# A change to a kernel

A Trainium2 kernel in raw Bass. Each change is traced through the code before it is run; then its result is given, and at the end why.

## The inputs

From the reference program:

~~~python
D_MODEL = 1024
BATCH = 1
SEQ = 256
DEPTH = 2
N_A_LAYERS = DEPTH // 2
N_B_LAYERS = DEPTH - N_A_LAYERS
RET_HEADS = 4
RET_QK_DIM = D_MODEL // RET_HEADS
RET_V_DIM = 2 * RET_QK_DIM
RET_CHUNK = 128
RET_THETA = 10000.0
RET_IN_WIDTH = 2 * RET_HEADS * RET_QK_DIM + 2 * RET_HEADS * RET_V_DIM
DIFF_HEADS = 8
DIFF_HEAD_DIM = D_MODEL // (2 * DIFF_HEADS)
DIFF_V_DIM = 2 * DIFF_HEAD_DIM
ROPE_THETA = 500000.0
ROPE_DIM = DIFF_HEAD_DIM // 4
Q_BLOCK = 128
PEER_HEADS = 8
PEER_N_KEYS = 128
PEER_N_EXPERTS = PEER_N_KEYS * PEER_N_KEYS
PEER_KEY_DIM = 256
PEER_TOPK = 16
PEER_CHUNK = 128
DN_ALPHA = (2 * DEPTH) ** 0.25
DN_BETA = (8 * DEPTH) ** -0.25
LN_EPS = 1e-5
DEPTH_2 = 1
CHUNK = 64
D_A = D_MODEL // 2
N_A = 64
H_A = D_A // N_A
LORA_W = max(32, int(round(1.8 * D_A ** 0.5 / 32)) * 32)
LORA_A = max(32, int(round(1.8 * D_A ** 0.5 / 32)) * 32)
LORA_G = max(32, int(round(0.6 * D_A ** 0.8 / 32)) * 32)
LNX_EPS = 64e-5
D_B = D_MODEL // 2
HD_B = 64
def setup_inputs(seed=0):
    out = dict(first_inputs(seed))
    for name, value in second_inputs(seed + 1).items():
        if name != "x":
            out[name + "_2"] = value
    return out
def setup_inputs(seed=0):
    import zlib
    import numpy as np
    out = dict(_drawn_inputs(seed))
    spreads = {}
    factors = {'diff_subln_g': 6.605,
     'rwkv_w_up_2': 8.0,
     'rwkv_a0_2': 5.395,
     'rwkv_k_k_2': 4.751,
     'rwkv_k_a_2': 3.59,
     'rwkv_lnx_g_2': 4.011,
     'rwkv_lnx_b_2': 8.0,
     'fox_q_norm_2': 7.01,
     'fox_k_norm_2': 7.829,
     'ffn2_norm_2': 3.04}
    for name, (base, spread) in spreads.items():
        noise = np.random.default_rng([zlib.crc32(name.encode()), seed]).standard_normal(out[name].shape)
        drawn = base * np.exp(spread * noise) if base else spread * noise
        out[name] = __import__('jax').numpy.asarray(drawn.astype(out[name].dtype))
    for name, factor in factors.items():
        out[name] = (out[name] * factor).astype(out[name].dtype)
    return out
~~~

## The kernel

This version passes the check below. Parts that the changes do not touch are left out, as marked.

~~~python
import math
from contextlib import ExitStack
import numpy as np
import concourse.bass as bass
from concourse import mybir
F32 = mybir.dt.float32
U32 = mybir.dt.uint32
FR = mybir.dt.float32r
ALU = mybir.AluOpType
ACT = mybir.ActivationFunctionType
AX = mybir.AxisListType.X
T = 256
DM = 1024
UNIT = 1024
NR = 4
NH = 3
ALPHA = 4.0 ** 0.25
LN_EPS = 1e-5
LNX_EPS = 64e-5
RMS_EPS = 1e-6
NEG = -1e30
ACT_ONEHOTS = 3
LAM_INIT = 0.8 - 0.6 * math.exp(-0.3)
COLS = {}
# ... lines 25 to 29 left out
NCOL = _n
CON = {}
_n = 0
for _name, _w in (("ident", 128), ("iota", 128), ("causal", 256), ("dcos", 16), ("dsin", 16), ("mhalf", 8),
                  ("bdones", 128), ("eye2", 64)):
    CON[_name] = _n
    _n += _w
NCON = _n
RT = 512 + 512 + 4 * 384
MK = 64 * 9
class Queue:
    def __init__(self, sem, chain):
        self.sem, self.chain = sem, chain
        self.n = 0
        self.ops = []
        self.free = False
    def put(self, fn, waits, sig=True):
        waits = list(waits)
        if self.chain and self.n and not self.free:
            waits.append((self.sem, self.n))
        if sig:
            self.n += 1
        self.ops.append((waits, fn, self.sem if sig else None))
        return (self.sem, self.n)
    def emit(self, eng):
        seen = {}
        for waits, fn, sem in self.ops:
            for s, v in waits:
                if seen.get(s.name, 0) < v:
                    seen[s.name] = v
                    eng.wait_ge(s, v)
            ins = fn(eng)
            if sem is not None:
                ins.then_inc(sem, 1)
class Elem(Queue):
    def tt(self, out, a, b, op, *w):
        return self.put(lambda e: e.tensor_tensor(out, a, b, op), w)
    def ts(self, out, a, s1, s2, op0, op1, *w):
        if s2 is None:
            return self.put(lambda e: e.tensor_scalar(out, a, s1, None, op0), w)
        return self.put(lambda e: e.tensor_scalar(out, a, s1, s2, op0, op1), w)
    def stt(self, out, a, s, b, op0, op1, *w):
        return self.put(lambda e: e.scalar_tensor_tensor(out=out, in0=a, scalar=s, in1=b, op0=op0, op1=op1), w)
    def copy(self, out, a, *w):
        return self.put(lambda e: e.tensor_copy(out, a), w)
    def set(self, out, v, *w):
        return self.put(lambda e: e.memset(out, v), w)
    def red(self, out, a, op, *w):
        return self.put(lambda e: e.tensor_reduce(out, a, AX, op), w)
    def recip(self, out, a, *w):
        return self.put(lambda e: e.reciprocal(out, a), w)
    def bn(self, out, a, *w):
        return self.put(lambda e: e.bn_stats(out, a), w)
    def bna(self, out, a, *w):
        return self.put(lambda e: e.bn_aggr(out, a), w)
    def max8(self, out, a, *w):
        return self.put(lambda e: e.max(out, a), w)
    def idx8(self, out, m, a, *w):
        return self.put(lambda e: e.max_index(out, m, a), w)
    def rep8(self, out, m, a, *w):
        return self.put(lambda e: e.match_replace(out, m, a, -3e38), w)
    def scan(self, out, a, b, *w):
        return self.put(lambda e: e.tensor_tensor_scan(out, a, b, 0.0, ALU.mult, ALU.add), w)
class Scalar(Queue):
    def act(self, out, a, f, *w, bias=0.0, scale=1.0, acc=None):
        if acc is None:
            return self.put(lambda e: e.activation(out, a, f, bias=bias, scale=scale), w)
        return self.put(lambda e: e.activation(out, a, f, bias=bias, scale=scale, accum_out=acc), w)
    def copy(self, out, a, *w):
        return self.put(lambda e: e.activation(out, a, ACT.Copy), w)
class Tensor(Queue):
    def mark(self):
        return (self.sem, self.n)
    def mm(self, out, l, r, start, stop, *w, sig=False):
        return self.put(lambda e: e.matmul(out, l, r, start=start, stop=stop), w, sig)
    def tr(self, out, a, ident, *w, sig=False):
        return self.put(lambda e: e.transpose(out, a, ident), w, sig)
class Bank:
    def __init__(self, t):
        self.ap = t[:, :]
        self.free = ()
def b3(ap, shape, at):
    return ap.unsqueeze(at).broadcast_to(shape)
def program(nc, A, out, stop=99):
    ctx = ExitStack()
    with ctx:
        def sb(name, n):
            return ctx.enter_context(nc.sbuf_tensor(name, [128, n], F32))
        def sem(name):
            return ctx.enter_context(nc.semaphore(name))
        def both(name, n):
            at = -(-nc.sbuf_base // 32) * 32
            t = sb(name, n)
            return t, nc.alloc_sbuf_tensor_at(name + "_r", [128, n], FR, offset=at)
        def sbr(name, n):
            return ctx.enter_context(nc.sbuf_tensor(name, [128, n], FR))
        W, WF = both("W", 32768)
# ... lines 127 to 134 left out
        small = sb("small", 128)
        selT = sb("selT", 768)
        nselt = sb("nsel", 256)
        nsel = nselt[:, :]
        oht, ohr = both("oht", 2048)
        xT = xTr[:, :].rearrange("p (c t) -> p c t", c=8)
        x = xt[:, :].rearrange("p (a d) -> p a d", a=2)
        banks = [Bank(ctx.enter_context(nc.psum_tensor(f"ps{i}", [128, 512], F32))) for i in range(8)]
        PE = Tensor(sem("s_pe"), False)
        DV = Elem(sem("s_dve"), True)
        PL = Elem(sem("s_pool"), True)
        AC = Scalar(sem("s_act"), True)
        def C(name, w=None):
            o = CON[name]
            return con[:, o:o + (w or {"ident": 128, "iota": 128, "causal": 256, "dcos": 16, "dsin": 16,
                                       "mhalf": 8, "bdones": 128, "eye2": 64}[name])]
        ident = C("ident")
        def pc(name, i=0, rows=slice(0, 128)):
            return col[rows, COLS[name] + i:COLS[name] + i + 1]
        top = [0]
        def alloc(n, at=None):
            if at is not None:
                top[0] = at
            o = top[0]
            top[0] += n
            assert top[0] <= 32768, top[0]
            return W[:, o:o + n]
        def parts(chunks):
            o = top[0]
            alloc(chunks * 512)
            return WF[:, o:o + chunks * 512].rearrange("p (c t) -> p c t", c=chunks)
        nb = [0]
        pool = [list(range(8))]
        def bank():
            b = banks[pool[0][nb[0] % len(pool[0])]]
            nb[0] += 1
            return b
        def weave(parts):
            parts = [[g, list(p), 0] for g, p in parts]
            whole, at = pool[0], nb[0]
            while parts:
                for q in list(parts):
                    pool[0], nb[0] = q[1], q[2]
                    if next(q[0], "end") == "end":
                        parts.remove(q)
                    q[2] = nb[0]
            pool[0], nb[0] = whole, at
# ... lines 182 to 184 left out
        def load(pairs, *w):
            s = load_sems[nl[0]]
            nl[0] += 1
            for i, (o, a) in enumerate(pairs):
                def go(e, o=o, a=a):
                    e.dma_start(o, a).then_inc(s, 16)
                PL.ops.append((list(w) if i == 0 else [], go, None))
            return (s, 16 * len(pairs))
        sem_ring = [sem(f"s_w{i}") for i in range(NR)]
        tiles = []
        released = []
        plan = []
        sub = [DV]
        done = {}
        used = {}
        def as32(ap):
            return ap.bitcast(F32)
        def arrive(i):
            return (sem_ring[i % NR], 16 * (i // NR + 1))
        def split(i):
            if i in done or i >= len(plan) or plan[i][1]:
                return
            n = sum(not raw for _, raw in plan[:i]) % NH
            r, h, l = ring[i % NR][:, :], hi[n][:, :], lo[n][:, :]
            t = AC.copy(h, r, arrive(i), *([used[n]] if n in used else []))
            q = sub[0]
            t = q.tt(l, r, as32(h), ALU.subtract, t)
            released[i] = t
            done[i] = (n, t)
# ... lines 214 to 227 left out
        def to_T(src, nchunk, dst, waits):
            toks = []
            for c in range(0, nchunk, 2):
                b = bank()
                k = 0
                for j in range(2):
                    for tt in range(2):
                        t = PE.tr(b.ap[:, j * 256 + tt * 128:j * 256 + tt * 128 + 128], src(tt, c + j), ident,
                                  *(list(waits) + list(b.free) if k == 0 else []), sig=k == 3)
                        k += 1
# ... lines 238 to 242 left out
        def to_parts(src, nchunk, dst, waits, gain=None):
            for c in range(0, nchunk, 2):
                b = bank()
                k = 0
                for j in range(2):
                    for tt in range(2):
                        t = PE.tr(b.ap[:, j * 256 + tt * 128:j * 256 + tt * 128 + 128], src(tt, c + j), ident,
                                  *(list(waits) + list(b.free) if k == 0 else []), sig=k == 3)
                        k += 1
                pv = b.ap.rearrange("p (j t) -> p j t", j=2)
                if gain is None:
                    e = AC.copy(dst[:, c:c + 2, 0:256], pv, t)
                    e = DV.tt(dst[:, c:c + 2, 256:512], pv, as32(dst[:, c:c + 2, 0:256]), ALU.subtract, e)
                else:
                    for j in range(2):
                        e = AC.act(dst[:, c + j, 0:256], pv[:, j, :], ACT.Identity, t, scale=pc(gain, c + j))
                    for j in range(2):
                        e = DV.stt(dst[:, c + j, 256:512], pv[:, j, :], pc(gain, c + j),
                                   as32(dst[:, c + j, 0:256]), ALU.mult, ALU.subtract, e)
                b.free = (e,)
            return [e]
        def mat_t(src, waits):
            n, (h, l), arr = take(src)
            b = bank()
            for k in range(8):
                PE.mm(b.ap, h[:, k * 128:k * 128 + 128], xT[:, k, :], k == 0, False,
                      *((arr, *waits, *b.free) if k == 0 else ()))
                tok = PE.mm(b.ap[:, 0:256], l[:, k * 128:k * 128 + 128], xT[:, k, 0:256], False, k == 7, sig=k == 7)
            used[n] = tok
            return b, tok
        HS = [oht[:, 0:256], oht[:, 256:512]]
# ... lines 274 to 276 left out
        def halves(out, b, tok, *w):
            u = hn[0] % 2
            hn[0] += 1
            t = AC.copy(hs[u], b.ap[:, 256:512], tok, *hs_used[u])
            t = DV.tt(out, b.ap[:, 0:256], hs[u], ALU.add, t, *w)
            hs_used[u] = (t,)
            b.free = (t,)
            return t
        def mat_n(srcs, waits):
            bs = [bank(), bank()]
            for q, src in enumerate(srcs):
                n, (h, l), arr = take(src)
# ... lines 289 to 301 left out
        def mat_out(srcs, lhs, waits, prep=None):
            bs = [bank() for _ in range(4)]
            n_ = len(srcs)
            pt = prep(0) if prep else None
# ... lines 306 to 330 left out
        def rsqrt(outp, inp, n, scale, eps, *w):
            t = DV.ts(outp, inp, scale, eps, ALU.mult, ALU.add, *w)
            mh = C("mhalf", 1)
            shp = list(outp.shape)
            return PL.tt(outp, outp, mh.broadcast_to(shp) if len(shp) == 2 else b3(mh, shp, 1), ALU.pow, t)
        def layer_norm(bs, tok, gbtok):
            for tt in range(2):
# ... lines 338 to 345 left out
            for tt in range(2):
                DV.ts(x[:, tt, :], x[:, tt, :], rs_mv[:, tt, 0:1], rs_r[:, tt:tt + 1], ALU.subtract, ALU.mult, t)
                DV.tt(x[:, tt, :], x[:, tt, :], gbt[:, 0:1024], ALU.mult, gbtok)
                t = DV.tt(x[:, tt, :], x[:, tt, :], gbt[:, 1024:2048], ALU.add)
            return t
        def rms(xs, xtok):
            for tt in range(2):
                t = AC.act(xs[:, tt, :], x[:, tt, :], ACT.Square, xtok, acc=rs_s[:, tt:tt + 1])
            t = rsqrt(rs_r, rs_s, 2, 1.0 / DM, RMS_EPS, t)
            for tt in range(2):
                t = DV.ts(xs[:, tt, :], x[:, tt, :], rs_r[:, tt:tt + 1], None, ALU.mult, None, t)
            return t
        def gb_load(i, *w):
            return load([(gbt[:, 0:1024], prow(2 * i, 1024)), (gbt[:, 1024:2048], prow(2 * i + 1, 1024))], *w)
        def prow(r, n):
            return A["prow"][r:r + 1, 0:n].broadcast_to([128, n])
        def flow():
# ... lines 363 to 366 left out
            def retention(xtok):
                CS, SC = tabs[:, 0:512], tabs[:, 512:1024]
# ... lines 369 to 378 left out
                ptok = None
                for h in range(4):
                    for z in range(2):
                        for j in range(2):
                            b, t = mat_t(A["ret_qk"][(h * 2 + z) * 2 + j], xtok)
                            halves(xq[z][:, j * 256:j * 256 + 256], b, t)
                        DV.tt(m1, xq[z], CS, ALU.mult, ldr)
                        DV.tt(m2, xq[z], SC, ALU.mult)
                        DV.tt(qk[z][:, 0:256], m1[:, 0:256], m1[:, 256:512], ALU.subtract)
                        qt = DV.tt(qk[z][:, 256:512], m2[:, 0:256], m2[:, 256:512], ALU.add)
                    bs, t = mat_n([A["ret_vg"][h * 8 + j] for j in range(4)], xtok)
                    for tt in range(2):
                        vt = AC.copy(v[tt], bs[tt].ap, t)
                        bs[tt].free = (vt,)
                    b = bank()
                    q, k = qk
                    for c in range(2):
                        PE.mm(b.ap[:, 0:256], k[:, c * 256:c * 256 + 128], q[:, c * 256:c * 256 + 256], c == 0, c == 1,
                              *((qt, *b.free) if c == 0 else ()))
                    for c in range(2):
                        t = PE.mm(b.ap[:, 256:384], k[:, c * 256 + 128:c * 256 + 256], q[:, c * 256 + 128:c * 256 + 256],
                                  c == 0, c == 1, sig=c == 1)
                    st_t = DV.tt(sT, b.ap[:, 0:384], masks[:, h, :], ALU.mult, t)
                    b.free = (st_t,)
                    bs, t = mat_n([A["ret_vg"][h * 8 + 4 + j] for j in range(4)], xtok)
                    for tt in range(2):
                        gt = AC.act(sg[tt], bs[tt].ap, ACT.Silu, t, *([ptok] if ptok else []))
                        bs[tt].free = (gt,)
                    ys = [bank(), bank()]
                    PE.mm(ys[0].ap, sT[:, 0:128], v[0], True, True, st_t, vt, *ys[0].free)
                    PE.mm(ys[1].ap, sT[:, 128:256], v[0], True, False, *ys[1].free)
                    t = PE.mm(ys[1].ap, sT[:, 256:384], v[1], False, True, sig=True)
                    for tt in range(2):
                        DV.bn(st[:, tt * 6:tt * 6 + 6], ys[tt].ap, t)
                        DV.bna(mv[:, tt * 2:tt * 2 + 2], st[:, tt * 6:tt * 6 + 6])
                    mvv = mv.rearrange("p (a s) -> p a s", a=2)
                    r = rsqrt(rr, mvv[:, :, 1], 2, 1.0, LN_EPS)
                    for tt in range(2):
                        d = DV.ts(yn[tt], ys[tt].ap, mv[:, tt * 2:tt * 2 + 1], rr[:, tt:tt + 1], ALU.subtract, ALU.mult, r)
                        ys[tt].free = (d,)
                        ptok = DV.tt(yn[tt], yn[tt], sg[tt], ALU.mult, gt)
                    if h == 3:
                        gbtok = gb_load(0, gt)
                    yt = to_parts(lambda tt, c: yn[tt][:, c * 128:c * 128 + 128], 4, ygT[:, h * 4:h * 4 + 4, :], [ptok])
                bs, t = mat_out([A["ret_out"][i] for i in range(16)], lambda k: ygT[:, k, :], yt)
                return layer_norm(bs, t, gbtok)
            xn = retention(xtok)
            def peer_flow(l, xn, gbi):
                xtok = to_parts(lambda tt, c: x[:, tt, c * 128:c * 128 + 128], 8, xT, [xn])
                Wv = W[:, :].rearrange("p (a t) -> p a t", t=256)
                A0 = 64
                qT = alloc(4096, A0 * 256).rearrange("p (c t) -> p c t", c=16)
                sc = [alloc(2048) for _ in range(2)]
                scw = alloc(2048)
                cand = alloc(2048)
                cw = alloc(256)
                s16 = alloc(256)
                i16f = alloc(256)
                topv, ev = alloc(128), alloc(128)
                jf = [alloc(128) for _ in range(2)]
                ssum, rinv = alloc(8), alloc(8)
                picks = [[alloc(128) for _ in range(3)] for _ in range(2)]
                i16u, posu, ju = alloc(256).bitcast(U32), alloc(128).bitcast(U32), alloc(128).bitcast(U32)
                for i in range(16):
                    b, t = mat_t(A["peer_q"][l * 16 + i], xtok)
                    qt = halves(qT[:, i, :], b, t)
                kt = [take(A["peer_k"][l * 2 + j], True) for j in range(2)]
                for tt in range(2):
                    for g in range(4):
                        b = bank()
                        for j in range(4):
                            hp = g * 4 + j
                            at = (hp % 8) * 128
                            t = PE.mm(b.ap[:, j * 128:j * 128 + 128], qT[:, hp, tt * 128:tt * 128 + 128],
                                      kt[hp // 8][1][:, at:at + 128], True, True,
                                      *((qt, kt[hp // 8][2], *b.free) if j == 0 else ()), sig=j == 3)
                        e = AC.copy(sc[tt][:, g * 512:g * 512 + 512], b.ap, t)
                        b.free = (e,)
                for i, _, _ in kt:
                    released[i] = t
                sctok = e
                ut = [oht[:, 512:768], oht[:, 768:1024]]
                utt = [(), ()]
                late = []
                def u_unit(i):
                    b, t = mat_t(A["peer_u"][l * 128 + i], xtok)
                    t = halves(ut[i % 2], b, t, *utt[i % 2])
                    e = gelu()
                    late.append((i, t))
                    return e
                def gelu():
                    e = None
                    if late:
                        i, t = late.pop()
                        e = AC.act(Wv[:, i, :], ut[i % 2], ACT.Gelu_apprx_tanh, t)
                        utt[i % 2] = (e,)
                    return e
                res = {}
                def topk():
                    for tt in range(2):
                        s = sc[tt].rearrange("p (c n) -> p c n", c=16)
                        sw = scw.rearrange("p (c n) -> p c n", c=16)
                        for c in range(16):
                            o = c * 16
                            DV.max8(s16[:, o:o + 8], s[:, c, :], sctok)
                            DV.idx8(i16u[:, o:o + 8], s16[:, o:o + 8], s[:, c, :])
                            DV.rep8(sw[:, c, :], s16[:, o:o + 8], s[:, c, :])
                            yield
                            DV.max8(s16[:, o + 8:o + 16], sw[:, c, :])
                            DV.idx8(i16u[:, o + 8:o + 16], s16[:, o + 8:o + 16], sw[:, c, :])
                            yield
                        DV.copy(i16f, i16u)
                        yield
                        sv = s16.rearrange("p (h z n) -> p h z n", h=8, z=2)
                        iv = i16f.rearrange("p (h z n) -> p h z n", h=8, z=2)
                        c4 = cand.rearrange("p (h i j) -> p h i j", h=8, i=16)
                        for h in range(8):
                            DV.tt(c4[:, h], b3(sv[:, h, 0, :], [128, 16, 16], 2), b3(sv[:, h, 1, :], [128, 16, 16], 1), ALU.add)
                            if h % 2:
                                yield
                        for h in range(8):
                            ch = cand[:, h * 256:h * 256 + 256]
                            o = h * 16
                            DV.max8(topv[:, o:o + 8], ch)
                            DV.idx8(posu[:, o:o + 8], topv[:, o:o + 8], ch)
                            DV.rep8(cw, topv[:, o:o + 8], ch)
                            yield
                            DV.max8(topv[:, o + 8:o + 16], cw)
                            DV.idx8(posu[:, o + 8:o + 16], topv[:, o + 8:o + 16], cw)
                            yield
                        tv = topv.rearrange("p (h k) -> p h k", h=8)
                        e3 = ev.rearrange("p (h k) -> p h k", h=8)
                        t = DV.tt(e3, tv, tv[:, :, 0:1].broadcast_to([128, 8, 16]), ALU.subtract)
                        t = AC.act(ev, ev, ACT.Exp, t)
                        yield
                        DV.red(ssum, e3, ALU.add, t)
                        DV.recip(rinv, ssum)
                        DV.tt(picks[tt][2].rearrange("p (h k) -> p h k", h=8), e3, b3(rinv, [128, 8, 16], 2), ALU.mult)
                        for z in range(2):
                            if z == 0:
                                DV.ts(ju, posu, 4, None, ALU.logical_shift_right, None)
                            else:
                                DV.ts(ju, posu, 15, None, ALU.bitwise_and, None)
                            DV.copy(jf[z], ju)
                            yield
                            eq = cand.rearrange("p (k j) -> p k j", j=16)
                            DV.tt(eq, b3(jf[z], [128, 128, 16], 2), b3(C("iota")[:, 0:16], [128, 128, 16], 1), ALU.is_equal)
                            yield
                            for h in range(8):
                                eh = eq[:, h * 16:h * 16 + 16, :]
                                DV.tt(eh, eh, b3(iv[:, h, z, :], [128, 16, 16], 1), ALU.mult)
                                if h % 2:
                                    yield
                            res["topk"] = DV.red(picks[tt][z], eq, ALU.add)
                            yield
                steps = topk()
                for i in range(64):
                    for _ in range(3):
                        next(steps, None)
                    u_unit(i)
                assert next(steps, "end") == "end"
                sv3 = selT[:, :].rearrange("p (z t) -> p z t", z=3)
                for tt in range(2):
                    b = bank()
                    for z in range(3):
                        t = PE.tr(b.ap[:, z * 128:z * 128 + 128], picks[tt][z], ident,
                                  *((res["topk"], *b.free) if z == 0 else ()), sig=z == 2)
                    DV.copy(sv3[:, :, tt * 128:tt * 128 + 128],
                            b.ap[:, 0:384].rearrange("p (z t) -> p z t", z=3), t)
                    selt = DV.ts(nsel[:, tt * 128:tt * 128 + 128], b.ap[:, 0:128], -1.0, None, ALU.mult, None)
                    b.free = (selt,)
                for i in range(64, 128):
                    u_unit(i)
                e = gelu()
                oh = [z[:, q * 1024:q * 1024 + 1024].rearrange("p (s z n) -> p s z n", s=4, z=2)
                      for z in (oht[:, :], xTt[:, :]) for q in range(2)]
                iota = C("iota")
                DV.free = True
                oused = [(e, PE.mark())] * 4
                prods = {}
                for g in range(64 + 2):
                    if g < 64:
                        p = g % 4
                        for s in range(4):
                            tk = g * 4 + s
                            tb = DV.ts(oh[p][:, s, 1, :], iota, sv3[:, 1, tk:tk + 1], sv3[:, 2, tk:tk + 1],
                                       ALU.is_equal, ALU.mult, selt, *oused[p])
                            if s < ACT_ONEHOTS:
                                ta = AC.act(oh[p][:, s, 0, :], iota, ACT.Abs, selt, *oused[p], bias=nsel[:, tk:tk + 1])
                                ta = AC.act(oh[p][:, s, 0, :], oh[p][:, s, 0, :], ACT.Relu, bias=1.0, scale=-1.0)
                            else:
                                tb = DV.ts(oh[p][:, s, 0, :], iota, sv3[:, 0, tk:tk + 1], None, ALU.is_equal, None)
                        b = bank()
                        for s in range(4):
                            t = PE.mm(b.ap[:, s * 128:s * 128 + 128], oh[p][:, s, 1, :], oh[p][:, s, 0, :], True, True,
                                      *((ta, tb, *b.free) if s == 0 else ()), sig=s == 3)
                        oused[p] = (t,)
                        prods[g] = (b, t)
                    if g >= 2:
                        b, t = prods[g - 2]
                        wg = Wv[:, :, (g - 2) * 4:(g - 2) * 4 + 4]
                        gt = DV.tt(wg, wg, b.ap.rearrange("p (s a) -> p a s", s=4), ALU.mult, t, e)
                        b.free = (gt,)
                gbtok = gb_load(gbi, prods[63][1])
                ohp = ohr[:, :].rearrange("p (s t) -> p s t", s=4)
                prep_used.clear()
                AC.free = True
                def prep(k):
                    v = ohp[:, k % 4, :]
                    t = AC.copy(v[:, 0:256], Wv[:, k, :], gt, *([prep_used[k % 4]] if k >= 4 else [prods[63][1]]))
                    return DV.tt(v[:, 256:512], Wv[:, k, :], as32(v[:, 0:256]), ALU.subtract, t)
                bs, t = mat_out([A["peer_v"][l * 128 + i] for i in range(128)], lambda k: ohp[:, k % 4, :], [gt], prep)
                DV.free = False
                AC.free = False
                return layer_norm(bs, t, gbtok)
            if stop > 1:
                xn = peer_flow(0, xn, 1)
            def softmax(b, kw, mask, s, p, mx, ss, t, *w):
                bv = b.ap.rearrange("p (m k) -> p m k", m=2)[:, :, 0:kw]
                d = DV.tt(s[:, :, 0:kw], bv, b3(mask, [128, 2, kw], 1), ALU.add, t, *w)
                b.free = (d,)
                DV.red(mx, s[:, :, 0:kw], ALU.max)
                d = DV.ts(mx, mx, -0.125, None, ALU.mult, None)
                for m in range(2):
                    a = AC.act(p[:, m, 0:kw], s[:, m, 0:kw], ACT.Exp, d, bias=mx[:, m:m + 1], scale=0.125,
                               acc=ss[:, m:m + 1])
                return a
            def diff(xn, gbi):
                lamt = alloc(256, 0)
                lp = alloc(128)
                ls = alloc(8)
                sub = alloc(128)
                lt = load([(lamt, prow(12, 256)), (sub, prow(11, 128))], xn)
                xtok = to_parts(lambda tt, c: x[:, tt, c * 128:c * 128 + 128], 8, xT, [xn])
                lv = lamt.rearrange("p (a b n) -> p a b n", a=2, b=2)
                DV.tt(lp.rearrange("p (a n) -> p a n", a=2), lv[:, :, 0, :], lv[:, :, 1, :], ALU.mult, lt)
                d = DV.red(ls[:, 0:2], lp.rearrange("p (a n) -> p a n", a=2), ALU.add)
                a = AC.act(ls[:, 2:4], ls[:, 0:2], ACT.Exp, d)
                DV.tt(ls[:, 4:5], ls[:, 3:4], ls[:, 2:3], ALU.subtract, a)
                nlam_t = DV.ts(ls[:, 5:6], ls[:, 4:5], -LAM_INIT, None, ALU.add, None)
                nlam = ls[:, 5:6]
                nat = [alloc(2048).rearrange("p (a d) -> p a d", a=2) for _ in range(3)]
# ... lines 621 to 650 left out
                def heads(tt, h0, ob):
# ... lines 652 to 657 left out
                    for h in range(h0, h0 + 4):
                        b = bank()
                        t = PE.mm(b.ap[:, 0:kw], qT[0:64, h, tt * 128:tt * 128 + 128], kT[0:64, h, 0:kw], True, True,
                                  *qkt, *b.free, sig=True)
# ... lines 662 to 667 left out
                        DV.tt(ss[:, 3:4], ss[:, 3:4], nlam, ALU.mult)
                        DV.ts(at[:, 0:kw], p[:, 0, 0:kw], ss[:, 2:3], None, ALU.mult, None, *trt)
                        d = DV.stt(at[:, 0:kw], p[:, 1, 0:kw], ss[:, 3:4], at[:, 0:kw], ALU.mult, ALU.add)
                        b = bank()
                        for kb in range(tt + 1):
                            t = PE.tr(b.ap[:, kb * 128:kb * 128 + 128], at[:, kb * 128:kb * 128 + 128], ident,
                                      *((d, *b.free) if kb == 0 else ()), sig=kb == tt)
                        trt = (t,)
# ... lines 676 to 689 left out
                for tt in range(2):
                    ov = o[:, tt, :].rearrange("p (h d) -> p h d", h=8)
                    DV.tt(sq[:, tt, :], o[:, tt, :], o[:, tt, :], ALU.mult, oc)
                    DV.red(rr[:, tt, :], sq[:, tt, :].rearrange("p (h d) -> p h d", h=8), ALU.add)
                    t = rsqrt(rr[:, tt, :], rr[:, tt, :], 8, 1.0 / 128, LN_EPS)
                    DV.tt(ov, ov, b3(rr[:, tt, :], [128, 8, 128], 2), ALU.mult, t)
                    t = DV.stt(ov, ov, 1.0 - LAM_INIT, b3(sub, [128, 8, 128], 1), ALU.mult, ALU.mult)
                oT = parts(8)
                tk = to_parts(lambda tt, c: o[:, tt, c * 128:c * 128 + 128], 8, oT, [t])
# ... lines 699 to 711 left out
                def cut(i, d):
                    a = AC.copy(hid[:, i, 0:256], t2[i % 2], d)
                    return DV.tt(hid[:, i, 256:512], t2[i % 2], as32(hid[:, i, 0:256]), ALU.subtract, a)
# ... lines 715 to 735 left out
            def mixer(xn):
# ... lines 737 to 739 left out
                BD = [alloc(2048, 0 if i == 0 else None).rearrange("p (u n) -> p u n", u=16) for i in range(5)]
                bon, gT, eL = alloc(1024), alloc(1024), alloc(1024)
                base = top[0]
                P = alloc(14 * 256).rearrange("p (c t) -> p c t", c=14)
                U = [alloc(514).rearrange("p (c t) -> p c t", c=2) for _ in range(2)]
# ... lines 745 to 749 left out
                FOX = 32768 - 3072
                assert top[0] <= FOX
                fnat.append(alloc(1024, FOX).rearrange("p (a d) -> p a d", a=2))
                fqT = alloc(1024).rearrange("p (c t) -> p c t", c=4)
                fkT = alloc(1024).rearrange("p (c t) -> p c t", c=4)
                mkp = eL[:, 0:MK]
                hs[:] = [tmp[:, 512:768], tmp[:, 768:1024]]
                nrm, wf = selT[:, 0:128], selT[:, 128:192]
                fz = [oht[0:8, 1536:1792], oht[0:8, 1792:2048], selT[0:8, 192:448], selT[0:8, 448:704]]
                c4 = lambda z: z.rearrange("p (c t) -> p c t", c=4)
                ldu = load([(upt[0:64, :], A["wup"]), (gpt[0:96, :], A["gup"])])
                fl = load([(nrm[:, 0:64], prow(9, 64)), (nrm[:, 64:128], prow(10, 64)), (wf, A["in_f"])])
                for i in range(5):
                    zt = PL.set(BD[i], 0.0, *xtok)
                for i in range(2):
                    zu = DV.set(U[i][:, :, 0:1], 0.0, *xtok)
                zr = DV.set(rst, 1.0)
                zr = DV.set(rst.rearrange("p (u t) -> p u t", u=16)[:, :, 0:1], 0.0)
                ut = [None, None]
                res = {}
                g4 = lambda z, g: z[:, g * 512:g * 512 + 512]
                un = lambda z, i: z[:, i * 128:i * 128 + 128]
                def rwkv():
# ... lines 773 to 786 left out
                    for c in range(0, 4, 2):
                        b = bank()
                        for j in range(2):
                            t = PE.mm(b.ap[:, j * 256:j * 256 + 256], upt[0:32, (c + j) * 128:(c + j) * 128 + 128],
# ... lines 791 to 793 left out
                        b.free = (e,)
                        b = bank()
                        for j in range(2):
                            t = PE.mm(b.ap[:, j * 256:j * 256 + 256], upt[32:64, (c + j) * 128:(c + j) * 128 + 128],
# ... lines 798 to 800 left out
                        b.free = (e,)
                        b = bank()
                        for j in range(2):
                            t = PE.mm(b.ap[:, j * 256:j * 256 + 256], gpt[0:96, (c + j) * 128:(c + j) * 128 + 128],
                                      P[0:96, 13, :], True, True, *(b.free if j == 0 else ()), sig=j == 1)
                        e = AC.copy(c4(gT)[:, c:c + 2, :], b.ap.rearrange("p (j t) -> p j t", j=2), t)
                        b.free = (e,)
                    DV.ts(lgd, lgd, -math.exp(-0.5), None, ALU.mult, None, e)
                    DV.scan(Lc, rst, lgd)
                    d = DV.tt(eP, Lc, lgd, ALU.subtract)
# ... lines 811 to 814 left out
                    for c in range(4):
                        DV.ts(c4(kk)[:, c, :], k_[:, c, :], pc("kk", c), None, ALU.mult, None)
                    d = DV.tt(tmp, kk, kk, ALU.mult)
                    yield
                    for c in range(0, 4, 2):
                        b = bank()
                        for j in range(2):
                            t = PE.mm(b.ap[:, j * 256:j * 256 + 256], C("bdones"), c4(tmp)[:, c + j, :], True, True,
                                      *((d, *b.free) if j == 0 else ()), sig=j == 1)
                        d2 = DV.ts(c4(kn)[:, c:c + 2, :], b.ap.rearrange("p (j t) -> p j t", j=2), 1e-24, None, ALU.max, None, t)
                        b.free = (d2,)
                    a = AC.act(kn, kn, ACT.Sqrt, d2)
# ... lines 827 to 829 left out
                    for c in range(4):
                        DV.ts(c4(kk)[:, c, :], c4(av)[:, c, :], 1.0, pc("ka", c), ALU.subtract, ALU.mult)
                        DV.stt(c4(kk)[:, c, :], c4(kk)[:, c, :], 1.0, k_[:, c, :], ALU.add, ALU.mult)
                    for c in range(4):
                        d = DV.stt(c4(tmp)[:, c, :], r_[:, c, :], pc("rk", c), c4(kk)[:, c, :], ALU.mult, ALU.mult)
                    for c in range(0, 4, 2):
                        b = bank()
                        for j in range(2):
                            t = PE.mm(b.ap[:, j * 256:j * 256 + 256], C("bdones"), c4(tmp)[:, c + j, :], True, True,
# ... lines 839 to 856 left out
                    LT = alloc(2048, base)
                    MT, BT, KT = alloc(2048), alloc(2048), alloc(2048)
                    X, XT = alloc(2048), alloc(2048)
                    CT, T1 = alloc(1024), alloc(1024)
                    Vs = alloc(1024)
                    res["o"] = alloc(1024)
                    assert top[0] <= FOX
                    h2 = lambda z, g: z[:, (g % 2) * 512:(g % 2) * 512 + 512]
                    uh = lambda z, i: z[:, (i % 8) * 128:(i % 8) * 128 + 128]
# ... lines 866 to 870 left out
                    def prod(lhs, rhs, g, *w):
                        b = bank()
                        for j in range(4):
                            t = PE.mm(b.ap[:, j * 128:j * 128 + 128], lhs(g * 4 + j), rhs(g * 4 + j), True, True,
                                      *((*w, *b.free) if j == 0 else ()), sig=j == 3)
                        return b, t
                    for g in range(4):
# ... lines 878 to 883 left out
                        DV.tt(v8(g4(X, g)), v8(b.ap), mm8(2), ALU.mult, t)
                        x0 = DV.tt(v4(g4(X, g)), v4(g4(X, g)), mm4(ident), ALU.add)
                        b.free = (x0,)
                        DV.tt(v8(g4(XT, g)), v8(g4(LT, g)), mm8(3), ALU.mult)
                        x0 = DV.tt(v4(g4(XT, g)), v4(g4(XT, g)), mm4(ident), ALU.add)
                    for lev in range(5):
                        for gp in (0, 2):
# ... lines 891 to 908 left out
                    for g in range(2):
                        b = bank()
                        for j in range(8):
                            i = g * 8 + j
# ... lines 913 to 917 left out
                    for bdm in (bBD, kBD):
                        for g in range(4):
                            b = bank()
                            for j in range(4):
                                t = PE.tr(b.ap[:, j * 128:j * 128 + 128], bdm[:, g * 4 + j, :], ident,
                                          *(b.free if j == 0 else ()), sig=j == 3)
                            nt = AC.copy(bdm[:, g * 4:g * 4 + 4, :].rearrange("p u n -> p (u n)"), b.ap, t)
# ... lines 925 to 927 left out
                    S = sc_[:, 0:256].rearrange("p (c v) -> p c v", c=4)
                    R = sc_[:, 256:512].rearrange("p (c v) -> p c v", c=4)
                    SA = sc_[:, 512:768].rearrange("p (c v) -> p c v", c=4)
                    Y = sc_[:, 1024:2048]
# ... lines 932 to 934 left out
                    for n in range(4):
                        b = bank()
                        for c in range(4):
                            i = c * 4 + n
# ... lines 939 to 944 left out
                        b.free = (rt,)
                        b = bank()
                        for c in range(4):
                            t = PE.mm(b.ap[:, c * 64:c * 64 + 64], un(XT, c * 4 + n), R[:, c, :], True, True,
# ... lines 949 to 952 left out
                        if n < 3:
                            b = bank()
                            for c in range(4):
                                i = c * 4 + n
                                o = b.ap[:, c * 64:c * 64 + 64]
                                PE.mm(o, bBD[:, i, :], SA[:, c, :], True, False, *((sat, *b.free) if c == 0 else ()))
                                t = PE.mm(o, kBD[:, i, :], Vu(i), False, True, sig=c == 3)
                            by = bank()
                        for_y = bank() if n == 3 else by
                        for c in range(4):
                            i = c * 4 + n
# ... lines 964 to 971 left out
                        if n < 3:
# ... lines 973 to 977 left out
                            for c in range(4):
                                st_tok = DV.ts(S[:, c, :], S[:, c, :], pC[:, c * 4 + n:c * 4 + n + 1], None,
                                               ALU.mult, None)
                            b.free = (st_tok,)
# ... lines 982 to 984 left out
                    sq = sc_[:, 0:1024].rearrange("p (u v) -> p u v", u=16)
                    DV.red(mu, y3, ALU.add, yt)
                    DV.ts(mu, mu, 1.0 / 64, None, ALU.mult, None)
                    DV.tt(y3, y3, b3(mu, [128, 16, 64], 2), ALU.subtract)
                    DV.tt(sq, y3, y3, ALU.mult)
                    DV.red(va, sq, ALU.add)
                    t = rsqrt(va, va, 16, 1.0 / 64, LNX_EPS)
                    for h in range(2):
# ... lines 993 to 995 left out
                    for g in range(2):
                        b = bank()
                        for j in range(8):
                            t = PE.mm(b.ap[:, j * 64:j * 64 + 64], aBD[:, g * 8 + j, :], C("eye2"), True, True,
                                      *((yd, *b.free) if j == 0 else ()), sig=j == 7)
                        for j in range(2):
                            c = g * 2 + j
                            d = DV.ts(yT[:, c * 256:c * 256 + 256], b.ap[:, j * 256:j * 256 + 256], pc("lg", c), pc("lb", c),
                                      ALU.mult, ALU.add, t)
                        b.free = (d,)
                    DV.tt(yT, yT, bon, ALU.add)
                    res["y"] = (yT, DV.tt(yT, yT, gT, ALU.mult), yt)
                def fox():
                    sqf = oht[:, 0:512].rearrange("p (h d) -> p h d", h=8)
                    rr = sm[:, 96:104]
                    for z in range(3):
                        bs, t = mat_n([A["in_fox"][z * 4 + j] for j in range(4)], xtok)
                        yield
                        for tt in range(2):
                            e = AC.copy(fnat[z][:, tt, :], bs[tt].ap, t)
                            bs[tt].free = (e,)
                            if z < 2:
                                nv = fnat[z][:, tt, :].rearrange("p (h d) -> p h d", h=8)
                                DV.tt(sqf, nv, nv, ALU.mult, e)
                                DV.red(rr, sqf, ALU.add)
                                t2 = rsqrt(rr, rr, 8, 1.0 / 64, RMS_EPS)
                                DV.tt(nv, nv, b3(rr, [128, 8, 64], 2), ALU.mult, t2)
                                yield
                                nd = DV.tt(nv, nv, b3(nrm[:, z * 64:z * 64 + 64], [128, 8, 64], 1), ALU.mult, fl)
                    b = bank()
                    for k in range(16):
                        t = PE.mm(b.ap[0:8, 0:256], wf[:, k // 2 * 8:k // 2 * 8 + 8],
                                  as32(xT[:, k // 2, k % 2 * 256:k % 2 * 256 + 256]), k == 0, k == 15,
                                  *((fl, *b.free) if k == 0 else ()), sig=k == 15)
                    d = DV.ts(fz[0], b.ap[0:8, 0:256], pc("fb", 0, slice(0, 8)), None, ALU.add, None, t)
                    b.free = (d,)
                    yield
                    a = AC.act(fz[1], fz[0], ACT.Abs, d)
                    a = AC.act(fz[1], fz[1], ACT.Exp, scale=-1.0)
                    a = AC.act(fz[1], fz[1], ACT.Ln, bias=1.0)
                    DV.ts(fz[0], fz[0], 0.0, None, ALU.min, None, a)
                    DV.tt(fz[0], fz[0], fz[1], ALU.subtract, a)
                    DV.set(fz[2], 1.0)
                    DV.scan(fz[3], fz[2], fz[0])
                    DV.ts(fz[0], fz[3], 8.0, None, ALU.mult, None)
                    fd = DV.ts(fz[1], fz[3], -8.0, None, ALU.mult, None)
                    c8, nc8 = fz[0], fz[1]
                    tq = to_T(lambda tt, c: fnat[0][:, tt, c * 128:c * 128 + 128], 4, fqT, [nd, fd])
# ... lines 1044 to 1051 left out
                    pt = strd = ()
                    while "o" not in res:
                        yield
                    o = res["o"].rearrange("p (a d) -> p a d", a=2)
                    ob = banks[7]
                    for tt in range(2):
                        kw = 128 * (tt + 1)
                        mask = C("causal")[:, 256 - kw:256]
                        for hp in range(4):
                            b = bank()
                            t = (*qkt, *b.free)
                            for m_ in range(2):
                                h = hp * 2 + m_
                                ov = b.ap[:, m_ * 256:m_ * 256 + kw]
                                q = slice(m_ * 64, m_ * 64 + 64)
                                row = ident[0:8, h:h + 1]
                                PE.mm(ov, fqT[q, hp, tt * 128:tt * 128 + 128], fkT[q, hp, 0:kw], True, False, *t)
                                PE.mm(ov, row.broadcast_to([8, 128]), nc8[:, 0:kw], False, False, fd)
# ... lines 1070 to 1075 left out
                            d = DV.tt(s[:, :, 0:kw], p[:, :, 0:kw], b3(ss[:, 2:4], [128, 2, kw], 2), ALU.mult)
                            b = bank()
                            for m_ in range(2):
                                for kb in range(tt + 1):
                                    t = PE.tr(b.ap[:, m_ * 256 + kb * 128:m_ * 256 + kb * 128 + 128],
                                              s[:, m_, kb * 128:kb * 128 + 128], ident,
                                              *((d, *b.free) if m_ + kb == 0 else ()), sig=m_ == 1 and kb == tt)
                            strd = (t,)
# ... lines 1084 to 1096 left out
                        yield
                    res["oc"] = (o, oc)
                weave([(rwkv(), [0, 1, 2, 3]), (fox(), [4, 5, 6])])
                yT, d, yt = res["y"]
                o, oc = res["oc"]
                top[0] = base + 1024
                m = alloc(2048).rearrange("p (a d) -> p a d", a=2)
                gate = alloc(2048).rearrange("p (a d) -> p a d", a=2)
                def gates(name, *w):
                    for nbk in range(2):
                        bs, t = mat_n([A[name][nbk * 4 + j] for j in range(4)], [yt, *xtok])
                        for tt in range(2):
                            e = AC.act(gate[:, tt, nbk * 512:nbk * 512 + 512], bs[tt].ap, ACT.Sigmoid, t, *w)
                            bs[tt].free = (e,)
                    return e
# ... lines 1112 to 1124 left out
                oT = parts(4)
                assert top[0] <= base + 8192 + 4096
                tk = to_parts(lambda tt, c: o[:, tt, c * 128:c * 128 + 128], 4, oT, [oc])
                ge = gates("in_gb", md)
# ... lines 1129 to 1163 left out
        plan[:] = tiles
        for q in (PE, DV, PL, AC):
            q.n, q.ops = 0, []
        for b in banks:
# ... lines 1168 to 1178 left out
        def _(eng):
            seen = {}
            for i, (src, _) in enumerate(tiles):
                if i >= NR:
                    s, v = released[i - NR]
                    if seen.get(s.name, 0) < v:
                        seen[s.name] = v
                        eng.wait_ge(s, v)
                eng.dma_start(ring[i % NR][:, :], src).then_inc(sem_ring[i % NR], 16)
            eng.wait_ge(xn[0], xn[1])
            eng.dma_start(out.rearrange("(a p) d -> p a d", p=128), x).then_inc(s_out, 16)
            eng.wait_ge(s_out, 16)
        @block.gpsimd
        def _(eng):
            seen = {}
            for waits, fn, sm_ in PL.ops:
                for s, v in waits:
                    if seen.get(s.name, 0) < v:
                        seen[s.name] = v
                        eng.wait_ge(s, v)
                ins = fn(eng)
                if sm_ is not None:
                    ins.then_inc(sm_, 1)
        @block.scalar
        def _(eng):
            AC.emit(eng)
        @block.vector
        def _(eng):
            DV.emit(eng)
        @block.tensor
        def _(eng):
            PE.emit(eng)
def tiles_t(w):
    n = w.shape[1]
    return w.reshape(8, 128, n // 128, 128).transpose(2, 1, 0, 3).reshape(n // 128, 128, UNIT)
def tiles_n(w):
    n = w.shape[1]
    return w.reshape(4, 2, 128, n // 512, 512).transpose(3, 0, 2, 1, 4).reshape(n // 128, 128, UNIT)
def tiles_o(w):
    return w.reshape(w.shape[0] // 128, 128, UNIT)
def constants():
    f = np.float32
    con = np.zeros((128, NCON), f)
    def put(name, a):
        con[:, CON[name]:CON[name] + a.shape[1]] = a
    p = np.arange(128)
    put("ident", np.eye(128, dtype=f))
    put("iota", np.tile(np.arange(128, dtype=f), (128, 1)))
    put("causal", np.concatenate([np.zeros((128, 128), f), np.where(p[None, :] <= p[:, None], 0, NEG).astype(f)], 1))
# ... lines 1228 to 1257 left out
    def lev(row, c, b):
        return same & (row // (2 * b) == c // (2 * b)) & ((row // b) % 2 == 1) & ((c // b) % 2 == 0)
# ... lines 1260 to 1289 left out
    def pc(name, a):
        a = a.reshape(-1, 128).T
        pcol[:, COLS[name]:COLS[name] + a.shape[1]] = a
# ... lines 1293 to 1312 left out
    def w13(a, b):
        c = np.stack([a.reshape(1024, 22, 128), b.reshape(1024, 22, 128)], 2).reshape(1024, 5632)
        return tiles_t(c)
# ... lines 1316 to 1334 left out
def kernel(stop=99, **inputs):
    import concourse.bacc as _bacc
    from concourse.bass_utils import run_bass_kernel_spmd as _run
    arrays = {k: np.ascontiguousarray(a) for k, a in layout({k: np.asarray(a) for k, a in inputs.items()}).items()}
    nc = _bacc.Bacc("TRN2", target_bir_lowering=False, num_devices=1)
    aps = {k: nc.dram_tensor(f"in_{k}", a.shape, mybir.dt.from_np(a.dtype), kind="ExternalInput").ap()
           for k, a in arrays.items()}
    out = nc.dram_tensor("out_0", (T, DM), F32, kind="ExternalOutput").ap()
    program(nc, aps, out, stop)
    r = _run(nc, [{f"in_{k}": a for k, a in arrays.items()}], core_ids=[0])
    return r.results[0]["out_0"].reshape(1, T, DM)
~~~

## The check

Each version is built for the chip and then run in the instruction-level simulator with its race detector on. The run must end, and the outputs must be finite and agree with the reference within bounds. A version can fail by a data race, a semaphore race, a deadlock, NaN or inf, wrong values, a read of memory that it has not written, or a refusal by the build. The simulator fills memory that was never written with NaN and refuses most reads of bytes that still belong to an earlier tile. The race detector takes semaphore waits and drains, with what follows from them, as order. Queue order serves between TensorE's matmuls and transposes, except in the row-tile case below; on another engine it does not order a compute instruction's write after an earlier compute instruction's read, whatever the distance. It also counts as data races, when nothing orders them, two engines on one PSUM bank and 32-partition quadrant, reads included; two matmuls from different row tiles of one tiling mode into one bank and quadrant; and two Pool instructions in which different Q7 cores both read or both write the same 16 partitions, the cores being counted from each operand's start partition. A wait on an engine's compute instruction covers its earlier compute instructions. Most reads of SBUF or PSUM bytes last written under another tensor's name are refused, padding included.

## Change 1, to the kernel above

~~~diff
--- before.py
+++ after.py
@@ -426,7 +426,7 @@
             def peer_flow(l, xn, gbi):
                 xtok = to_parts(lambda tt, c: x[:, tt, c * 128:c * 128 + 128], 8, xT, [xn])
                 Wv = W[:, :].rearrange("p (a t) -> p a t", t=256)
-                A0 = 64
+                A0 = 69
                 qT = alloc(4096, A0 * 256).rearrange("p (c t) -> p c t", c=16)
                 sc = [alloc(2048) for _ in range(2)]
                 scw = alloc(2048)
@@ -529,30 +529,30 @@
                                 DV.tt(eh, eh, b3(iv[:, h, z, :], [128, 16, 16], 1), ALU.mult)
                                 if h % 2:
                                     yield
-                            res["topk"] = DV.red(picks[tt][z], eq, ALU.add)
+                            d = DV.red(picks[tt][z], eq, ALU.add)
                             yield
-                steps = topk()
-                for i in range(64):
-                    for _ in range(3):
-                        next(steps, None)
-                    u_unit(i)
-                assert next(steps, "end") == "end"
-                sv3 = selT[:, :].rearrange("p (z t) -> p z t", z=3)
-                for tt in range(2):
                     b = bank()
                     for z in range(3):
                         t = PE.tr(b.ap[:, z * 128:z * 128 + 128], picks[tt][z], ident,
-                                  *((res["topk"], *b.free) if z == 0 else ()), sig=z == 2)
+                                  *((d, *b.free) if z == 0 else ()), sig=z == 2)
                     DV.copy(sv3[:, :, tt * 128:tt * 128 + 128],
                             b.ap[:, 0:384].rearrange("p (z t) -> p z t", z=3), t)
-                    selt = DV.ts(nsel[:, tt * 128:tt * 128 + 128], b.ap[:, 0:128], -1.0, None, ALU.mult, None)
-                    b.free = (selt,)
-                for i in range(64, 128):
+                    res["sel"] = DV.ts(nsel[:, tt * 128:tt * 128 + 128], b.ap[:, 0:128], -1.0, None, ALU.mult, None)
+                    b.free = (res["sel"],)
+                sv3 = selT[:, :].rearrange("p (z t) -> p z t", z=3)
+                sub[0] = PL
+                steps = topk()
+                for i in range(128):
+                    for _ in range(1 + i % 2):
+                        end = next(steps, "end")
+                    assert i < A0 + 24 or end == "end"
                     u_unit(i)
                 e = gelu()
+                sub[0] = DV
                 oh = [z[:, q * 1024:q * 1024 + 1024].rearrange("p (s z n) -> p s z n", s=4, z=2)
                       for z in (oht[:, :], xTt[:, :]) for q in range(2)]
                 iota = C("iota")
+                selt = res["sel"]
                 DV.free = True
                 oused = [(e, PE.mark())] * 4
                 prods = {}
~~~

### Trace

1. The hunks, in order.
- Hunk 1: `A0` goes from 64 to 69, moving every `alloc` of `peer_flow` in `W` up by 1280 columns.
- Hunk 2a: `res["topk"]` becomes a local `d`; the 64-trip driver loop and the `for tt in range(2):` over the transposes are removed; the transpose block keeps its indentation and now sits in `topk`. It touches `picks`, one PSUM bank, `selT`, `nsel`.
- Hunk 2b: `sv3` is defined before `topk()` is started; `sub[0] = PL`; one loop over 128 units with 1 or 2 generator steps each; a new assert; `sub[0] = DV` afterwards.
- Hunk 2c: `selt = res["sel"]`.

2. Space in `W`. The sizes add up as qT 4096, sc 4096, scw 2048, cand 2048, cw/s16/i16f 768, topv/ev 256, jf 256, ssum/rinv 16, picks 768, i16u/posu/ju 512: 14864 columns. The start is 69·256 = 17664 and the end 32528, which is 130112 bytes of 131072. `assert top[0] <= 32768` holds with 240 columns spare.

3. Step count. Per `tt`: 32 yields for the first max8 loop, 1 after `DV.copy(i16f, i16u)`, 4, 16, 1 after the Exp, and 7 per `z` (14): 68. Both tiles give 136, and call 137 returns "end". The old loop made 192 calls, more than enough, so no constant disagrees. The new loop has made 3(i+1)/2 calls after odd i: 135 after i=89, 136 at i=90, and calls 137 and 138 at i=91, both "end". The assert needs "end" from i=93 on, and an exhausted generator keeps returning it. The assert holds.

4. Do the gelu writes overrun live scratch? `u_unit(i)` writes `Wv[:, i-1, :]`, since `gelu()` pops the previous unit. In rows of 256 columns: qT 69–84, sc[0] 85–92, sc[1] 93–100, scw 101–108, the rest above.
- Rows 69–84 (qT) were last read by the score matmuls. `AC.copy(sc..., t)` waited on them and `AC` is chained, so later gelus follow.
- Row 85 is written in `u_unit(86)`. Tile 0 finished its steps at call 68, about i=45. The gelu waits on the `DV.tt` of `halves`, and `DV` is chained here, so the earlier reads of sc[0] are complete.
- Row 93 is written in `u_unit(94)`, after `topk` ended at i=91; the same `DV` token covers all vector work of `topk`.
- `picks` starts at column 31248, row 122. The PE transposes read it at i=91; `DV.copy(sv3..., t)` waits on them, and the gelu of row 122 waits on a later `DV` token.
No overlap is unordered.

5. Where does the transpose block run? In `topk`, `def topk():` stands at 16 spaces, `for tt in range(2):` at 20, the loop body at 24. The context line `b = bank()` stands at 20 spaces, the depth it had as body of the removed 16-space `for tt` loop, and the diff does not re-indent it. The added `res["sel"] = ...` is also at 20. The block is therefore a sibling of the `for tt` loop and runs once, after it, on call 137, with `tt` left at 1 and `d` the last `DV.red(picks[1][1], ...)`.

6. What the block writes. The transposes read `picks[1][0..2]` into bank columns 0:384, waiting on `d` and `b.free`. `DV.copy` writes `sv3[:, :, 128:256]` and `DV.ts` writes `nsel[:, 128:256]`. `picks[0]` is computed and never transposed. Columns 0:128 of each `z` of `sv3`, and `nsel[:, 0:128]`, get no write here.

7. Who else writes those bytes before the first read? `nselt = sb("nsel", 256)` appears in the printed code only in that `DV.ts` and in the bias read. `selT` is also used in `mixer` (`nrm, wf = selT[:, 0:128], selT[:, 128:192]`), but `peer_flow(0, xn, 1)` is called straight after `retention`, before `mixer`. Parts of `retention` are left out; the printed lines show no write to either tensor before the first `peer_flow`.

8. The one-hot loop, first trip: g=0, s=0, tk=0. `DV.ts(oh[p][:, s, 1, :], iota, sv3[:, 1, tk:tk + 1], sv3[:, 2, tk:tk + 1], ...)` reads `selT` columns 256 and 512, and `AC.act(..., bias=nsel[:, tk:tk + 1])` reads `nsel` column 0. All three were never written. This holds for tk = 0..127 (g = 0..31); g=32 (tk=128) up to g=63 (tk=255) read written columns. The wait on `selt` is met, so these reads do execute. The simulator fills unwritten memory with NaN: `is_equal` gives 0, times NaN gives NaN in `oh`, and the Abs with a NaN bias gives NaN too. The matmul carries it into PSUM, `DV.tt(wg, wg, ...)` into `Wv`, and `mat_out` into `x` for tokens 0–127. The check names a read of unwritten memory as a failure of its own, and that read comes ahead of the NaN it produces.

9. The bank taken inside the generator. `bank()` advances the same round-robin counter; the first transpose waits on `b.free`, set by an earlier `halves`, and `b.free = (res["sel"],)` guards the next user. Only `DV` reads the bank. PE waits on `d`, issued earlier on `DV`; `DV.copy` waits on that PE token; no cycle forms.

10. `sub[0] = PL`. `split` now issues `PL.tt(l, r, as32(h), ALU.subtract, t)`. All operands are in SBUF and span 128 partitions, so the ban on GpSimd access to PSUM (the Trainium skill, "PSUM — Partial Sum Buffer") is not touched, and each Q7 core keeps its own 16 partitions. It waits on the `AC.copy`, which waited on `arrive(i)` and `used[n]`, so the write to `lo[n]` follows the last matmul that read it. `PL` is chained. `released[i]` and `done[i]` carry the Pool token, which the ring DMA waits on. `take` and the declaration of `lo` are left out. The `as32(h)` view indicates float32r for `hi` and `lo`; on a float32r output from GpSimd the Trainium skill does not say, so a refusal by the build cannot be derived or excluded from the printed lines.

11. Removed waits: `res["topk"]` on the first transpose is replaced by `d`, the same instruction. The old tile-0 transposes and their `b.free` leave together with their bank. `res["sel"]` exists by i=91, before `selt` is read.

12. Weighing. Space, step counts and the row overlaps close. The certain fault on every schedule is steps 5–8: the tile-0 halves of `selT` and `nsel` are never written and are read at tk=0 of the first `peer_flow`. The unwritten read is met first and NaN in the output follows from it, so a report as NaN is the second candidate. A build refusal of the Pool subtraction would come earlier but rests on unseen lines. The forecast is a failure by a read of unwritten memory.

Verdict before the run: it reads memory that it has not written, or goes out of bounds (chance of passing: 3 in 100).

### Result

The version read memory that it had not written, or went out of bounds.

~~~text
RuntimeError: Attempt to read data for sbuf tensor nsel (id: 25) accessed memory that's uninitialized
~~~

## Trying a fix

Steps 5 to 8 found this fault: the message's `nsel` is the tensor whose columns 0:128 have no writer, read first at `tk = 0`. The block has to run once per tile, so it moves into the `for tt in range(2):` loop.

~~~diff
--- before.py
+++ after.py
@@ -532,12 +532,12 @@
                             d = DV.red(picks[tt][z], eq, ALU.add)
                             yield
-                    b = bank()
-                    for z in range(3):
-                        t = PE.tr(b.ap[:, z * 128:z * 128 + 128], picks[tt][z], ident,
-                                  *((d, *b.free) if z == 0 else ()), sig=z == 2)
-                    DV.copy(sv3[:, :, tt * 128:tt * 128 + 128],
-                            b.ap[:, 0:384].rearrange("p (z t) -> p z t", z=3), t)
-                    res["sel"] = DV.ts(nsel[:, tt * 128:tt * 128 + 128], b.ap[:, 0:128], -1.0, None, ALU.mult, None)
-                    b.free = (res["sel"],)
+                        b = bank()
+                        for z in range(3):
+                            t = PE.tr(b.ap[:, z * 128:z * 128 + 128], picks[tt][z], ident,
+                                      *((d, *b.free) if z == 0 else ()), sig=z == 2)
+                        DV.copy(sv3[:, :, tt * 128:tt * 128 + 128],
+                                b.ap[:, 0:384].rearrange("p (z t) -> p z t", z=3), t)
+                        res["sel"] = DV.ts(nsel[:, tt * 128:tt * 128 + 128], b.ap[:, 0:128], -1.0, None, ALU.mult, None)
+                        b.free = (res["sel"],)
                 sv3 = selT[:, :].rearrange("p (z t) -> p z t", z=3)
                 sub[0] = PL
~~~

Both halves of `selT` and `nsel` are now written, and the last `res["sel"]` covers both through the chained `DV`. The block has no yield, so the total stays 136; tile 0's block runs on call 69, at i=45, and the assert holds. The gelu rows reach `picks` only later. The remaining risk is a race around the Pool subtraction in `split`, whose waits partly rest on left-out lines; it looks ordered, so a pass is likely. Chance of passing: 88 in 100.

The patched version passed the check.

The run confirms that indenting the block closes the unwritten read and that the Pool subtraction passes with its waits; the patched version was not run on a chip. It cures the fault: both tiles are transposed, and `A0 = 69`, the 128-unit loop and `sub[0] = PL` stay. Nothing of the change is given up, and no wait is added. The forecast's remark on a race in `split` rested partly on left-out lines, as it said.

## Why change 1 failed

The rule comes from the check's text: a version can fail by a read of memory that it has not written. `AC.act(..., bias=...)` in the one-hot loop is the only printed reader of the tensor named. A wait on `selt` orders that read after the writes that were issued, and cannot supply a write that was not.

Before the change, the removed `for tt in range(2):` ran the block for both tiles, and the chained `DV` let the tile-1 token cover the tile-0 writes.

The code settles that a chip would be harmed too (not run): `picks[0]` is never transposed, so tokens 0 to 127 would pick experts from stale bytes.

The trace in hindsight. The forecast was right. Step 5 decided it by counting the indentation, and steps 6 to 8 followed it to the first read; these steps hold.

Step 7 rested on left-out parts of `retention`. The message names no column, but it shows that nothing there had written every byte of `nsel` that was read. Step 8 also named unwritten `selT` columns, which the message does not mention; the patched version writes them through the same repair.

Step 10 rested on the left-out `take` and declaration of `lo`. The build accepted the Pool subtraction, and the patched version keeps `sub[0] = PL`. The check reported the unwritten read before any NaN, as step 12 ranked it.

To carry over. When a block indexed by a loop variable is moved into another function or generator, count its indentation against the loop it should belong to. Then list which slices of each destination it writes and compare them with all the slices that are read, the first index included.
